# A change to a kernel

A Trainium2 kernel in Tile for eight cores. Each change is traced through the code before it is run; then its result is given, and at the end why.

## The inputs

From the reference program:

~~~python
D_MODEL = 1024
BATCH = 1
SEQ = 512
DEPTH = 2
DEC_BATCH = 1
DEC_SEQ = 256
PAST_LEN = 128
N_META = 16
BLOCK = 128
WINDOW = 128
N_HEADS = 8
N_KV_HEADS = 2
GQA_GROUP = N_HEADS // N_KV_HEADS
HEAD_DIM = 64
Q_DIM = N_HEADS * HEAD_DIM
KV_DIM = N_KV_HEADS * HEAD_DIM
POOL_DIM = D_MODEL // 2
POOL_WINDOWS = (2, 4, 8, 16)
N_POOL_GROUPS = len(POOL_WINDOWS)
POOL_GROUP = POOL_DIM // N_POOL_GROUPS
IN_DIM = Q_DIM + 2 * KV_DIM + POOL_DIM
MIX_DIM = Q_DIM + POOL_DIM
N_FOURIER_GROUPS = 4
FOURIER_GROUP = D_MODEL // N_FOURIER_GROUPS
D_FF = 2816
N_EVEN = (DEPTH + 1) // 2
N_ODD = DEPTH // 2
EPS = 1e-6
NEG_INF = -1e30
kernel_name = "hybrid_bidir_swa_pool_fnet_encoder"
_drawn_inputs = setup_float32
def setup_float32(seed: int = 0) -> dict:
    key = jax.random.key(0)
    ks = jax.random.split(key, 20)
    f32 = jnp.float32
    def nrm(k, shape, scale):
        return jax.random.normal(k, shape, f32) * scale
    def gain(k, shape):
        return 1.0 + 0.02 * jax.random.normal(k, shape, f32)
    return {
        "x_prompt": nrm(ks[0], (BATCH, SEQ, D_MODEL), 1.0),
        "x_sample": nrm(ks[1], (DEC_BATCH, DEC_SEQ, D_MODEL), 1.0),
        "meta_tokens": nrm(ks[2], (N_META, D_MODEL), 1.0),
        "norm_ffn1": gain(ks[3], (DEPTH, D_MODEL)),
        "ffn1_w_gate": nrm(ks[4], (DEPTH, D_MODEL, D_FF), D_MODEL ** -0.5),
        "ffn1_w_up": nrm(ks[5], (DEPTH, D_MODEL, D_FF), D_MODEL ** -0.5),
        "ffn1_w_down": nrm(ks[6], (DEPTH, D_FF, D_MODEL), D_FF ** -0.5),
        "norm_mix": gain(ks[7], (DEPTH, D_MODEL)),
        "w_in_ap": nrm(ks[8], (N_EVEN, D_MODEL, IN_DIM), D_MODEL ** -0.5),
        "attn_sink": nrm(ks[9], (N_EVEN, N_HEADS), 0.5),
        "pool_w": nrm(ks[10], (N_EVEN, N_POOL_GROUPS, POOL_GROUP, POOL_GROUP), POOL_GROUP ** -0.5),
        "pool_scale": gain(ks[11], (N_EVEN, POOL_DIM)),
        "w_out_ap": nrm(ks[12], (N_EVEN, MIX_DIM, D_MODEL), MIX_DIM ** -0.5),
        "w_out_fourier": nrm(ks[13], (N_ODD, D_MODEL, D_MODEL), D_MODEL ** -0.5),
        "norm_ffn2": gain(ks[14], (DEPTH, D_MODEL)),
        "ffn2_w_gate": nrm(ks[15], (DEPTH, D_MODEL, D_FF), D_MODEL ** -0.5),
        "ffn2_w_up": nrm(ks[16], (DEPTH, D_MODEL, D_FF), D_MODEL ** -0.5),
        "ffn2_w_down": nrm(ks[17], (DEPTH, D_FF, D_MODEL), D_FF ** -0.5),
        "norm_final": gain(ks[18], (D_MODEL,)),
    }
def setup_float32(seed=0):
    import zlib
    import numpy as np
    out = dict(_drawn_inputs(seed))
    spreads = {}
    factors = {'norm_ffn1': 5.222,
     'norm_mix': 3.657,
     'attn_sink': 60.352,
     'pool_scale': 5.024,
     'norm_ffn2': 6.078,
     'norm_final': 8.391}
    for name, (base, spread) in spreads.items():
        noise = np.random.default_rng([zlib.crc32(name.encode()), seed]).standard_normal(out[name].shape)
        drawn = base * np.exp(spread * noise) if base else spread * noise
        out[name] = __import__('jax').numpy.asarray(drawn.astype(out[name].dtype))
    for name, factor in factors.items():
        out[name] = (out[name] * factor).astype(out[name].dtype)
    return out
def setup_inputs():
    return {k: jnp.asarray(v).astype(jnp.bfloat16) for k, v in setup_float32(0).items()}
~~~

## The kernel

This version passes the check below. Parts that the changes do not touch are left out, as marked.

~~~python
import math
import ml_dtypes
import numpy as np
import concourse.bass as bass
import concourse.tile as tile
from concourse import mybir
BF = mybir.dt.bfloat16
F32 = mybir.dt.float32
I32 = mybir.dt.int32
AF = mybir.ActivationFunctionType
ALU = mybir.AluOpType
ALL = ("core_a", "core_b", "hbm")
GROUPS = [list(range(8))]
EPS = 1e-6
D = 1024
FF = 352
MT = [(0, 128), (128, 128), (256, 96)]
CH = [
    dict(name="P1", seq=0, pos=0, T=256, tiles=[(0, 128), (128, 128)]),
    dict(name="P2", seq=0, pos=256, T=272, tiles=[(0, 128), (128, 128), (256, 16)]),
    dict(name="S", seq=1, pos=0, T=272, tiles=[(0, 128), (128, 128), (256, 16)]),
]
SEQS = [528, 272]
SEQ_TILES = [[(128 * i, min(128, L - 128 * i)) for i in range((L + 127) // 128)] for L in SEQS]
# ... lines 25 to 39 left out
def _bf(a):
    return np.ascontiguousarray(np.asarray(a, dtype=np.float64).astype(np.float32).astype(ml_dtypes.bfloat16))
def _dft(n, rows, cols, scale, fn):
    k = (np.outer(rows, cols) % n).astype(np.float64)
    return fn(2 * np.pi * k / n) * scale
def _consts():
# ... lines 46 to 51 left out
    c["slopes"] = np.ascontiguousarray(np.tile((2.0 ** -(np.arange(8) + 1.0))[:, None, None], (1, 128, 1)).astype(np.float32))
# ... lines 53 to 57 left out
        nt = len(SEQ_TILES[s])
# ... lines 59 to 63 left out
    nt = sum(len(x) for x in SEQ_TILES)
    pb = np.zeros((8, 128, nt, 144))
    for r in range(8):
        w = (2, 4, 8, 16)[r // 2]
        j = 0
        for s, L in enumerate(SEQS):
            B = np.zeros((L, L))
# ... lines 71 to 82 left out
def kernel(tc, ins, outs):
# ... lines 84 to 86 left out
    def pool(name, bufs, psum=False):
        cm = tc.psum_pool(name=name, bufs=bufs) if psum else tc.sbuf_pool(name=name, bufs=bufs)
        pools.append(cm)
        return cm.__enter__()
    P = pool("persist", 1)
    X = pool("xload", 3)
    W = pool("work", 3)
    W2 = pool("work2", 2)
    PG = pool("pg", 2, True)
    PD = pool("pd", 3, True)
    PM = pool("pm", 1, True)
    def dma(out, in_, eng=None):
        return (eng or nc.sync).dma_start(out=out, in_=in_)
    def load(name, shape, dt, src, eng=None, tag=None):
        t = P.tile(shape, dt, name=name, tag=tag, bufs=3) if tag else P.tile(shape, dt, name=name)
        dma(t[:], src, eng)
        return t
    def x_rows(ch, off, n):
        src = ins["x_prompt"] if ch["seq"] == 0 else ins["x_sample"]
        a = ch["pos"] + off
        parts = []
        if a < 16:
            parts.append((0, 16 - a, ins["meta_tokens"][a:16, :]))
            parts.append((16 - a, n - (16 - a), src[0, 0 : a + n - 16, :]))
        else:
            parts.append((0, n, src[0, a - 16 : a - 16 + n, :]))
        return parts
    xt = {}
    def load_x(ci):
        for ti, (o, n) in enumerate(CH[ci]["tiles"]):
            t = X.tile([128, D], BF, name="xt", tag="xt", bufs=8)
            for p0, pn, src in x_rows(CH[ci], o, n):
                dma(t[p0 : p0 + pn, :], src)
            xt[ci, ti] = t
    wg, wu, wd = {}, {}, {}
    def load_w(f, l, which):
        k = (f, l)
        if which == "g":
            wg[k] = load("wg%d%d" % k, [128, 8, FF], BF, ins["ffn%d_w_gate" % f][l].rearrange("(k p) f -> p k f", p=128), tag="wg")
        elif which == "u":
            wu[k] = load("wu%d%d" % k, [128, 8, FF], BF, ins["ffn%d_w_up" % f][l].rearrange("(k p) f -> p k f", p=128), tag="wu")
        else:
            t = P.tile([128, 3, D], BF, name="wd%d%d" % k, tag="wd", bufs=3)
            src = ins["ffn%d_w_down" % f][l]
            dma(t[:, 0:2, :], src[0:256, :].rearrange("(k p) f -> p k f", p=128))
            dma(t[0:96, 2, :], src[256:352, :])
            wd[k] = t
    ident = P.tile([128, 128], BF, name="ident")
    grow = P.tile([8, 128], BF, name="grow")
    growb = P.tile([9, 128], BF, name="growb")
    gcol = P.tile([128, 17], F32, name="gcol")
    grow1 = P.tile([1, 128], BF, name="grow1")
    gcol1 = P.tile([128, 1], F32, name="gcol1")
    tiny = P.tile([1, 2], F32, name="tiny")
# ... lines 141 to 157 left out
    zeros = P.tile([128, 512], BF, name="zeros")
    nc.vector.memset(zeros[:], 0.0)
    ones = P.tile([128, 1], BF, name="ones")
    nc.vector.memset(ones[:], 1.0)
    hb = [P.tile([128, 8, c["T"] + 4], BF, name="hb" + c["name"]) for c in CH]
    own = [P.tile([128, c["T"] + 4], BF, name="own" + c["name"]) for c in CH]
    send = [P.tile([128, 8, c["T"]], BF, name="send" + c["name"]) for c in CH]
    recv = [P.tile([128, 8, c["T"]], BF, name="recv" + c["name"]) for c in CH]
    h = [P.tile([128, c["T"]], F32, name="h" + c["name"]) for c in CH]
    rbc = [None] * 3
    rtok = [None] * 3
    bg = []
    owner = []
    vt = [P.tile([128, 3], F32, name="v" + c["name"]) for c in CH]
    def drip(n=1):
        for _ in range(min(n, len(bg))):
            bg.pop(0)()
    def flush():
        drip(len(bg))
        del owner[:]
    def merge(old):
        new = bg[:]
        del bg[:]
        while old or new:
            if old:
                bg.append(old.pop(0))
            if new:
                bg.append(new.pop(0))
    def newton(v, r):
        d = {}
        def t(k, dt=F32):
            d[k] = W2.tile([128, 3], dt, name="n" + k, tag="n" + k)
            return d[k]
        def half_step(last):
            def f1():
                y = d["y"]
                nc.vector.tensor_tensor(t("a")[:], y[:], y[:], op=ALU.mult)
            def f2():
                nc.vector.scalar_tensor_tensor(t("b")[:], in0=d["a"][:], scalar=-0.5, in1=v[:], op0=ALU.mult, op1=ALU.mult)
            def f3():
                y = d["y"]
                o = r if last else t("z")
                nc.vector.scalar_tensor_tensor(o[:], in0=d["b"][:], scalar=1.5, in1=y[:], op0=ALU.add, op1=ALU.mult)
                d["y"] = o
            return [f1, f2, f3]
        def g1():
            nc.vector.tensor_single_scalar(t("s", I32)[:], v[:].bitcast(I32), 1, op=ALU.logical_shift_right)
        def g2():
            nc.vector.tensor_scalar(t("y")[:].bitcast(I32), d["s"][:], -1.0, float(0x5F3759DF), op0=ALU.mult, op1=ALU.add)
        return [g1, g2] + half_step(False) + half_step(True)
    def finish_stats(ci):
        owner.append(ci)
        r = W.tile([128, 3], F32, name="rt", tag="rt%d" % ci, bufs=2)
        rh = W.tile([128, 3], BF, name="rh", tag="rh%d" % ci, bufs=2)
        rl = W.tile([128, 3], BF, name="rl", tag="rl%d" % ci, bufs=2)
        rtok[ci] = (r, rh, rl)
        bg.extend(newton(vt[ci], r))
        bg.append(lambda: nc.vector.tensor_copy(rh[:], r[:]))
        bg.append(lambda: nc.vector.tensor_tensor(rl[:], r[:], rh[:], op=ALU.subtract))
    def seed_stats(ci, src):
        bg.append(lambda: nc.vector.tensor_scalar(vt[ci][:], src[:], 1.0 / D, EPS, op0=ALU.mult, op1=ALU.add))
    def prep_gains():
        ps = PM.tile([128, 16], BF, name="psg0", tag="pm")
        nc.tensor.transpose(ps[:, :8], grow[:], ident[:8, :8])
        nc.vector.tensor_copy(gcol[:, :8], ps[:, :8])
    def prep_gains2():
        ps = PM.tile([128, 16], BF, name="psg1", tag="pm")
        nc.tensor.transpose(ps[:, :9], growb[:], ident[:9, :9])
        nc.vector.tensor_copy(gcol[:, 8:17], ps[:, :9])
    sst = [P.tile([128, 3], F32, name="ss" + c["name"]) for c in CH]
    for t in sst:
        nc.vector.memset(t[:], 0.0)
    def pro_square(ci, ti):
        n = CH[ci]["tiles"][ti][1]
        x = xt[ci, ti]
        junk = W2.tile([128, D], BF, name="junk", tag="junk")
        if ci == 2 and ti == 1:
            nc.vector.tensor_tensor_reduce(junk[:n, :], x[:n, :], x[:n, :], 1.0, 0.0, ALU.mult, ALU.add, sst[ci][:n, ti : ti + 1])
        else:
            nc.scalar.activation(junk[:n, :], x[:n, :], AF.Square, accum_out=sst[ci][:n, ti : ti + 1])
    def pro_stats(ci):
        seed_stats(ci, sst[ci])
        finish_stats(ci)
    def pro_transpose(ci, spare=False):
        ch = CH[ci]
        for ti, (o, n) in enumerate(ch["tiles"]):
            x = xt[ci, ti]
            if spare:
                ps = PG.tile([128, 8, 128], BF, name="pst", tag="gu"[ti % 2])
            else:
                ps = PD.tile([128, 8, 128], BF, name="pst", tag="pd")
            for k in range(8):
                nc.tensor.transpose(ps[:, k, :n], x[:n, 128 * k : 128 * k + 128], ident[:n, :n])
            if (ci, ti) != (2, 1):
                nc.vector.tensor_tensor(hb[ci][:, :, o : o + n], ps[:, :, :n], gcol[:, 0:8].unsqueeze(2).broadcast_to([128, 8, n]), op=ALU.mult)
            else:
                for k in range(8):
                    nc.scalar.activation(hb[ci][:, k, o : o + n], ps[:, k, :n], AF.Copy, scale=gcol[:, k : k + 1])
    def pro_resid(ci):
        ch = CH[ci]
        ps2 = PM.tile([128, 512], BF, name="pst2", tag="pm")
        for ti, (o, n) in enumerate(ch["tiles"]):
            nc.tensor.transpose(ps2[:, o : o + n], xt[ci, ti][:n, bass.ds(pid_p * 128, 128)], ident[:n, :n])
        nc.scalar.copy(h[ci][:], ps2[:, : ch["T"]])
    def exchange_rs(ci):
        with tc.collective(replica_groups=GROUPS, shared_outs=[recv[ci][:]], sems=1, stream="c%d" % ci) as cc:
            inc = cc.remote_dma_broadcast_einops(recv[ci][:], send[ci][:], remote_sem=cc.sems[0], rearrange="R p S f -> S p R f")
            cc.wait_inc(cc.sems[0], inc, acquire=[recv[ci][:]])
    def exchange_ag(ci):
        with tc.collective(replica_groups=GROUPS, shared_outs=[hb[ci][:]], sems=1, stream="c%d" % ci) as cc:
            inc = cc.remote_dma_broadcast_einops(hb[ci][:], own[ci][:], remote_sem=cc.sems[0], repeat="R p f -> S p R f")
            cc.wait_inc(cc.sems[0], inc, acquire=[hb[ci][:]])
    relieve = [False]
    def publish1(ci, gain):
        T = CH[ci]["T"]
        sq = W.tile([128, 272], BF, name="sq", tag="sq")
        nc.scalar.activation(sq[:, :T], h[ci][:], AF.Square)
        if relieve[0]:
            nc.scalar.activation(own[ci][:, :T], h[ci][:], AF.Copy, scale=gain)
        else:
            nc.vector.tensor_scalar(own[ci][:, :T], h[ci][:], gain, None, op0=ALU.mult)
        return sq
    def token_sums(tl, sq, dst):
        ps = PM.tile([128, 4], F32, name="pss", tag="pm")
        nt = len(tl)
        full = sum(1 for _, n in tl if n == 128)
        for i, (o, n) in enumerate(tl):
            nc.tensor.matmul(ps[:n, i : i + 1], sq[:, o : o + n], ones[:], start=True, stop=True)
        cp = nc.scalar.copy if relieve[0] else nc.vector.tensor_copy
        cp(dst[:, 0:full], ps[:, :full])
        if full < nt:
            n = tl[-1][1]
            cp(dst[:n, full:nt], ps[:n, full:nt])
    def publish2(ci, sq):
        T = CH[ci]["T"]
        token_sums(CH[ci]["tiles"], sq, own[ci][:, T : T + 4])
        exchange_ag(ci)
    def norm_stats(ci, mix=False):
        T = CH[ci]["T"]
        old = []
        if mix:
            old = bg[:]
            del bg[:]
        else:
            flush()
        sv = W.tile([128, 3], F32, name="nsv", tag="nsv%d" % ci, bufs=2)
        bg.append(lambda: nc.vector.tensor_reduce(sv[:], hb[ci][:, :, T : T + 3].rearrange("p r t -> p t r"), axis=mybir.AxisListType.X, op=ALU.add))
        seed_stats(ci, sv)
        finish_stats(ci)
        merge(old)
    def norm_bc(ci):
        ch = CH[ci]
        if ci in owner:
            flush()
        _, rh, rl = rtok[ci]
        pb = PM.tile([128, 512], F32, name="prb", tag="pm")
        for i, (o, n) in enumerate(ch["tiles"]):
            for j, t in enumerate((rh, rl)):
                nc.tensor.matmul(pb[:, o : o + n], t[:n, i : i + 1].broadcast_to([n, 128]), ident[:n, :n], start=j == 0, stop=j == 1)
        b = W.tile([128, 272], F32, name="rb", tag="rb%d" % ci, bufs=1)
        nc.scalar.copy(b[:, : ch["T"]], pb[:, : ch["T"]])
        rbc[ci] = b
    scl = [0.5] * 3
    def ffn(ci, f, l, late=False, hooks={}, dve_evac=(2, 5), tanh=False):
        scl[ci] = 0.25 if tanh else 0.5
        T = CH[ci]["T"]
        key = (f, l)
        act = W2.tile([128, 3, 272], BF, name="act", tag="act")
        pgs, pus, pds, tg = {}, {}, {}, {}
        def hook(n):
            for fn in hooks.get(n, ()):
                fn()
        def gate(mi):
            m0, mn = MT[mi]
            pgs[mi] = pg = PG.tile([128, 512], F32, name="psg", tag="g")
            for k in range(8):
                nc.tensor.matmul(pg[:mn, :T], wg[key][:, k, m0 : m0 + mn], hb[ci][:, k, :T], start=k == 0, stop=k == 7)
        def up(mi):
            m0, mn = MT[mi]
            pus[mi] = pu = PG.tile([128, 512], F32, name="psu", tag="u")
            for k in range(8):
                nc.tensor.matmul(pu[:mn, :T], wu[key][:, k, m0 : m0 + mn], hb[ci][:, k, :T], start=k == 0, stop=k == 7)
        sg = {}
        def et(mi):
            m0, mn = MT[mi]
            sg[mi] = s = W.tile([128, 272], F32, name="sg", tag="sg")
            t = W.tile([128, 272], F32, name="tg", tag="tg")
            nc.vector.tensor_tensor(t[:mn, :T], pgs[mi][:mn, :T], rbc[ci][:mn, :T], op=ALU.mult)
            drip()
            if tanh:
                tg[mi] = t
                nc.scalar.activation(s[:mn, :T], t[:mn, :T], AF.Tanh, scale=0.5)
            else:
                nc.scalar.activation(s[:mn, :T], t[:mn, :T], AF.Silu)
        def eu(mi):
            m0, mn = MT[mi]
            if tanh:
                u = W.tile([128, 272], F32, name="sg2", tag="sg2")
                nc.vector.scalar_tensor_tensor(u[:mn, :T], in0=sg[mi][:mn, :T], scalar=1.0, in1=tg[mi][:mn, :T], op0=ALU.add, op1=ALU.mult)
                drip()
                sg[mi] = u
            nc.vector.tensor_tensor(act[:mn, mi, :T], pus[mi][:mn, :T], sg[mi][:mn, :T], op=ALU.mult)
            drip()
        def down(m, k0, k1):
            if k0 == 0:
                if m < 3 or m > 4:
                    pds[m] = PD.tile([128, 512], F32, name="psd", tag="pd")
                else:
                    pds[m] = PG.tile([128, 512], F32, name="psd", tag="gu"[m - 3])
            for ki in range(k0, k1):
                kn = MT[ki][1]
                nc.tensor.matmul(pds[m][:, :T], wd[key][:kn, ki, 128 * m : 128 * m + 128], act[:kn, ki, :T], start=ki == 0, stop=ki == 2)
        def evac(m):
            if m in dve_evac:
                nc.vector.tensor_copy(send[ci][:, m, :], pds[m][:, :T])
                drip()
            else:
                nc.scalar.copy(send[ci][:, m, :], pds[m][:, :T])
        gate(0)
        if not late:
            norm_bc(ci)
        hook("g0")
        up(0)
        if late:
            hook("p1")
            gate(1)
            hook("p2")
# ... lines 385 to 418 left out
    def reduce_a(ci):
        T = CH[ci]["T"]
        a = W2.tile([128, 4, 272], BF, name="ra", tag="ra", bufs=1)
        nc.vector.tensor_tensor(a[:, :, :T], recv[ci][:, 0:4, :], recv[ci][:, 4:8, :], op=ALU.add)
        drip()
        b = W2.tile([128, 2, 272], BF, name="rb2", tag="rb2", bufs=1)
        nc.vector.tensor_tensor(b[:, :, :T], a[:, 0:2, :T], a[:, 2:4, :T], op=ALU.add)
        drip()
        half[ci] = b
    def reduce_steps(ci):
        T = CH[ci]["T"]
        st = {}
        def s0():
            st["a"] = a = W2.tile([128, 4, 272], BF, name="ra", tag="ra", bufs=1)
            nc.vector.tensor_tensor(a[:, :, :T], recv[ci][:, 0:4, :], recv[ci][:, 4:8, :], op=ALU.add)
            drip()
        def s1():
            st["b"] = b = W2.tile([128, 2, 272], BF, name="rb2", tag="rb2", bufs=1)
            nc.vector.tensor_tensor(b[:, :, :T], st["a"][:, 0:2, :T], st["a"][:, 2:4, :T], op=ALU.add)
            drip()
        def s2():
            st["c"] = c = W2.tile([128, 272], F32, name="rc", tag="rc", bufs=1)
            nc.vector.tensor_tensor(c[:, :T], st["b"][:, 0, :T], st["b"][:, 1, :T], op=ALU.add)
            drip()
        def s3():
            st["d"] = d = W2.tile([128, 272], F32, name="rd", tag="rd", bufs=1)
            nc.vector.scalar_tensor_tensor(d[:, :T], in0=st["c"][:, :T], scalar=scl[ci], in1=rbc[ci][:, :T], op0=ALU.mult, op1=ALU.mult)
            drip()
        def s4():
            nc.vector.tensor_tensor(h[ci][:], h[ci][:], st["d"][:, :T], op=ALU.add)
            drip()
        return s0, s1, s2, s3, s4
    def reduce_b(ci, kind):
        T = CH[ci]["T"]
        b = half[ci]
        c = W2.tile([128, 272], F32, name="rc", tag="rc", bufs=1)
        nc.vector.tensor_tensor(c[:, :T], b[:, 0, :T], b[:, 1, :T], op=ALU.add)
        drip()
        if kind == "ffn":
            d = W2.tile([128, 272], F32, name="rd", tag="rd", bufs=1)
# ... lines 459 to 465 left out
    w_in = P.tile([128, 8, 256], BF, name="w_in")
    w_o = P.tile([128, 8, 128], BF, name="w_o")
    w_pg = P.tile([128, 4, 128], BF, name="w_pg")
    wpl = P.tile([128, 4, 128], BF, name="wpl")
    wplT = P.tile([128, 4, 128], BF, name="wplT")
    negd = P.tile([128, 384], BF, name="negd")
    bias = P.tile([128, 384], F32, name="abias")
    slp1 = P.tile([128, 1], F32, name="slp1")
    sinkb = P.tile([128, 1], BF, name="sinkb")
    sink = P.tile([128, 1], F32, name="sink")
    poolb = P.tile([128, 8, 144], BF, name="poolb")
    sbufs = [P.tile([128, 385], F32, name="s_%d" % i) for i in range(3)]
# ... lines 478 to 491 left out
    def prep_mixer():
        pg1 = PD.tile([128, 2], BF, name="pg1", tag="pd")
        nc.tensor.transpose(pg1[:, 0:1], grow1[:], ident[:1, :1])
        nc.vector.tensor_copy(gcol1[:], pg1[:, 0:1])
        nc.vector.tensor_scalar(bias[:], negd[:], slp1[:], None, op0=ALU.mult)
        nc.vector.tensor_scalar(sink[:], sinkb[:], -1.0, None, op0=ALU.mult)
        for s in sbufs:
            nc.vector.tensor_copy(s[:, 384:385], sink[:])
        pt = PD.tile([128, 4, 128], BF, name="wplT", tag="pd")
        for g in range(4):
            nc.tensor.transpose(pt[:, g, :], wpl[:, g, :], ident[:])
        nc.vector.tensor_tensor(wplT[:], pt[:], gcol[:, G_PS : G_PS + 4].unsqueeze(2).broadcast_to([128, 4, 128]), op=ALU.mult)
    def prep_mixer2():
        for hf in range(2):
            pw = PD.tile([128, 4, 128], F32, name="pwc", tag="pd")
            for q in range(4):
                r = 4 * hf + q
                nc.tensor.matmul(pw[64:128, q, :], wplT[:, r // 2, 64 * (r % 2) : 64 * (r % 2) + 64], w_pg[:, r // 2, :], start=True, stop=True)
            nc.scalar.copy(w_o[64:128, 4 * hf : 4 * hf + 4, :], pw[64:128])
    qT = [P.tile([64, L], BF, name="qT%d" % s) for s, L in enumerate(SEQS)]
    kT = [P.tile([64, L], BF, name="kT%d" % s) for s, L in enumerate(SEQS)]
    vu = [[P.tile([128, 128], BF, name="vu%d_%d" % (s, i)) for i in range(len(SEQ_TILES[s]))] for s in range(2)]
    mixT = [P.tile([128, c["T"]], BF, name="mixT" + c["name"]) for c in CH]
    def in_proj(ci):
# ... lines 516 to 518 left out
        def qk():
            st["pq"] = pq = PD.tile([128, 512], F32, name="pqk", tag="pd")
            for k in range(8):
                nc.tensor.matmul(pq[:, :T], w_in[:, k, 0:128], hb[ci][:, k, :T], start=k == 0, stop=k == 7)
        def v(i):
            o, n = ch["tiles"][i]
            st["v", i] = pv = PD.tile([128, 512], F32, name="pvu", tag="pd")
            for k in range(8):
                nc.tensor.matmul(pv[:n, :128], hb[ci][:, k, o : o + n], w_in[:, k, 128:256], start=k == 0, stop=k == 7)
        def ve(i):
            o, n = ch["tiles"][i]
            nc.scalar.activation(vu[s][(pos + o) // 128][:n, :], st["v", i][:n, :128], AF.Copy, scale=rtok[ci][0][:n, i : i + 1])
        def qke():
            pq = st["pq"]
            nc.vector.scalar_tensor_tensor(qT[s][:, pos : pos + T], in0=pq[0:64, :T], scalar=-0.125, in1=rbc[ci][0:64, :T], op0=ALU.mult, op1=ALU.mult)
            drip()
            nc.vector.tensor_tensor(kT[s][:, pos : pos + T], pq[64:128, :T], rbc[ci][64:128, :T], op=ALU.mult)
            drip()
        return qk, v, ve, qke
    class Attn:
        def __init__(self, s, i):
            self.s, self.i = s, i
            L = SEQS[s]
            self.q0, self.qn = SEQ_TILES[s][i]
            self.k0, self.k1 = max(0, self.q0 - 128), min(L, self.q0 + 256)
            self.kn = self.k1 - self.k0
            self.lo = 384 - self.kn
            self.kts = [j for j in range(len(SEQ_TILES[s])) if self.k0 <= SEQ_TILES[s][j][0] < self.k1]
        def score_pe(self):
            s, qn = self.s, self.qn
            self.ps = PG.tile([128, 512], F32, name="pqk2", tag="g")
            nc.tensor.matmul(self.ps[:qn, : self.kn], qT[s][:, self.q0 : self.q0 + qn], kT[s][:, self.k0 : self.k1], start=True, stop=True)
        def score(self, sb):
            qn, lo = self.qn, self.lo
            c0 = self.k0 - (self.q0 - 128)
            m = W.tile([128, 1], F32, name="am", tag="am")
            nc.vector.tensor_tensor_reduce(sb[:qn, lo:384], self.ps[:qn, : self.kn], bias[:qn, c0 : c0 + self.kn], 1.0, sink[:qn, :], ALU.add, ALU.min, m[:qn, :])
            drip()
            self.pe = W.tile([128, 385], BF, name="ape", tag="ape")
            self.den = W.tile([128, 1], F32, name="aden", tag="aden")
            nc.scalar.activation(self.pe[:qn, lo:385], sb[:qn, lo:385], AF.Exp, bias=m[:qn, :], scale=-1.0, accum_out=self.den[:qn, :])
        def normalize(self):
            qn, lo = self.qn, self.lo
            rec = W.tile([128, 1], F32, name="arec", tag="arec")
            nc.vector.reciprocal(rec[:qn, :], self.den[:qn, :])
            drip()
            self.pn = W.tile([128, 384], BF, name="apn", tag="apn")
            nc.vector.tensor_scalar(self.pn[:qn, lo:384], self.pe[:qn, lo:384], rec[:qn, :], None, op0=ALU.mult)
            drip()
        def flip(self):
            s, qn = self.s, self.qn
            pt = PM.tile([128, 3, 128], BF, name="apt", tag="pm")
            self.pT = W.tile([128, 3, 128], BF, name="apT", tag="apT")
            for a, j in enumerate(self.kts):
                ko, kk = SEQ_TILES[s][j]
                c = self.lo + ko - self.k0
                nc.tensor.transpose(pt[:kk, a, :qn], self.pn[:qn, c : c + kk], ident[:qn, :qn])
            nf = sum(1 for j in self.kts if SEQ_TILES[s][j][1] == 128)
            if nf:
                nc.scalar.copy(self.pT[:, :nf, :qn], pt[:, :nf, :qn])
            if nf < len(self.kts):
                kk = SEQ_TILES[s][self.kts[-1]][1]
                nc.scalar.copy(self.pT[:kk, nf, :qn], pt[:kk, nf, :qn])
        def mix(self):
            s, i, qn, q0 = self.s, self.i, self.qn, self.q0
            self.po = po = PG.tile([128, 512], F32, name="apo", tag="u")
            base = 0 if s == 0 else len(SEQ_TILES[0])
            srcs = [(i, 8, 0, qn)]
            if i > 0:
                srcs.append((i - 1, 136, 0, min(8, qn)))
            if i + 1 < len(SEQ_TILES[s]):
                srcs.append((i + 1, 0, qn - 8, 8))
            for a, (j, b0, o0, w) in enumerate(srcs):
                kk = SEQ_TILES[s][j][1]
# ... lines 593 to 596 left out
        def put(self):
            ci = 2 if self.s else (0 if self.i < 2 else 1)
            q0 = self.q0 - CH[ci]["pos"]
            nc.scalar.copy(mixT[ci][:, q0 : q0 + self.qn], self.po[:, : self.qn])
    def mix_ag(ci):
        with tc.collective(replica_groups=GROUPS, shared_outs=[recv[ci][:]], sems=1, stream="c%d" % ci) as cc:
            inc = cc.remote_dma_broadcast_einops(recv[ci][:], mixT[ci][:], remote_sem=cc.sems[0], repeat="R p f -> S p R f")
            cc.wait_inc(cc.sems[0], inc, acquire=[recv[ci][:]])
    def out_proj(ci):
        T = CH[ci]["T"]
        pf = PD.tile([128, 512], F32, name="pso", tag="pd")
        for r in range(8):
            nc.tensor.matmul(pf[:, :T], w_o[:, r, :], recv[ci][:, r, :], start=r == 0, stop=r == 7)
        nc.vector.tensor_tensor(h[ci][:], h[ci][:], pf[:, :T], op=ALU.add)
        drip()
    wf = P.tile([128, 8, 128], BF, name="wf")
    dftf = P.tile([128, 2, 2, 256], BF, name="dftf")
    dftl = [P.tile([128, len(SEQ_TILES[s]), 2, L], BF, name="dftl%d" % s) for s, L in enumerate(SEQS)]
    wcs = P.tile([128, 8, 256], BF, name="wcs")
    ftok = [[P.tile([128, 256], BF, name="ft%d_%d" % (s, i)) for i in range(len(SEQ_TILES[s]))] for s in range(2)]
    def gate_tile(t):
        v = t[:].rearrange("p a b -> p (a b)") if len(t.shape) == 3 else t[:].rearrange("p a b c -> p (a b c)")
        nc.vector.memset(v[0:1, 0:1], 0.0)
    def load_wf():
        gate_tile(wf)
        gate_tile(dftf)
        dma(wf[:], ins["w_out_fourier"][0].rearrange("(k p) f -> p k f", p=128))
        dma(dftf[:], cst["dftf"][:, :, :, :])
    def load_dft(s):
        gate_tile(dftl[s])
        dma(dftl[s][:], cst["dftl%d" % s][:, :, :, :])
    def prep_fourier(cs, m):
        wv = wf[:].rearrange("p (g k) f -> p g k f", k=2)
        ov = wcs[:].rearrange("p (g m) f -> p g m f", m=2)
        pw = PD.tile([128, 4, 128], F32, name="pwf", tag="pd")
        for k in range(2):
            nc.tensor.matmul(pw[:], dftf[:, cs, k, 128 * m : 128 * m + 128], wv[:, :, k, :], start=k == 0, stop=k == 1)
        nc.scalar.copy(ov[:, :, m, 128 * cs : 128 * cs + 128], pw[:])
    def fourier1(ci):
        ch = CH[ci]
        s, pos = ch["seq"], ch["pos"]
        flush()
        for i, (o, n) in enumerate(ch["tiles"]):
            pf = PG.tile([128, 512], F32, name="pf1", tag="g" if i % 2 else "u")
            for k in range(8):
                nc.tensor.matmul(pf[:n, :256], hb[ci][:, k, o : o + n], wcs[:, k, :], start=k == 0, stop=k == 7)
            nc.scalar.activation(ftok[s][(pos + o) // 128][:n, :], pf[:n, :256], AF.Copy, scale=rtok[ci][0][:n, i : i + 1])
    def fourier2(ci):
        ch = CH[ci]
        T, s, pos = ch["T"], ch["seq"], ch["pos"]
        pf = PD.tile([128, 512], F32, name="pf2", tag="pd")
        nt = len(SEQ_TILES[s])
        for i, (o, n) in enumerate(SEQ_TILES[s]):
            for cs in range(2):
                nc.tensor.matmul(pf[:, :T], ftok[s][i][:n, 128 * cs : 128 * cs + 128], dftl[s][:n, i, cs, pos : pos + T], start=i == 0 and cs == 0, stop=i == nt - 1 and cs == 1)
        nc.vector.tensor_tensor(h[ci][:], h[ci][:], pf[:, :T], op=ALU.add)
    fins = [[(16, 128), (144, 112)], [(0, 128), (128, 128), (256, 16)], [(16, 128), (144, 128)]]
    finw = [260, 388, 276]
    fin = [P.tile([128, w], BF, name="fin%d" % i) for i, w in enumerate(finw)]
    finall = [hb[0], P.tile([128, 8, finw[1]], BF, name="fina1"), hb[2]]
    def fin_init():
        for ci in range(3):
            nc.gpsimd.memset(fin[ci][:], 0.0)
    def fin_pub(ci, sq):
        tl = fins[ci]
        nt = len(tl)
        pt = PD.tile([128, 512], BF, name="pft", tag="pd")
        for i, (o, n) in enumerate(tl):
            nc.tensor.transpose(pt[:n, 128 * i : 128 * i + 128], own[ci][:, o : o + n], ident[:])
        full = sum(1 for _, n in tl if n == 128)
        nc.scalar.copy(fin[ci][:, : 128 * full], pt[:, : 128 * full])
        if full < nt:
            n = tl[-1][1]
            nc.scalar.copy(fin[ci][:n, 128 * full : 128 * nt], pt[:n, 128 * full : 128 * nt])
        token_sums(tl, sq, fin[ci][:, 128 * nt : 128 * nt + 4])
        with tc.collective(replica_groups=GROUPS, shared_outs=[finall[ci][:]], sems=1, stream="c%d" % ci) as cc:
            inc = cc.remote_dma_broadcast_einops(finall[ci][:], fin[ci][:], remote_sem=cc.sems[0], repeat="R p f -> S p R f")
            cc.wait_inc(cc.sems[0], inc, acquire=[finall[ci][:]])
    identf = P.tile([128, 128], F32, name="identf")
    gfin = P.tile([128, 128], BF, name="gfin")
    facc = P.tile([128, 2], F32, name="facc")
    def fin_init2():
        nc.vector.memset(facc[:], 0.0)
        nc.vector.memset(gfin[0:1, 0:1], 0.0)
        dma(gfin[:], ins["norm_final"][:].rearrange("(o p) -> o p", o=1).broadcast_to([128, 128]))
        nc.scalar.copy(identf[:], ident[:])
    halves = [fins[0][0], fins[0][1]]
    FW = 130
    def flat(t, a, n, w):
        return t[:].rearrange("p a b -> p (a b)")[:, a : a + n * w].rearrange("p (a b) -> p a b", a=n)
    hs = [flat(send[0], 0, 8, 128), flat(send[0], 1024, 8, 112)]
    hr = [flat(recv[0], 0, 8, 128), flat(recv[0], 1024, 8, 112)]
    hf = [fin[0][:, 0:FW], fin[0][:, FW : 2 * FW]]
    ha = [flat(hb[0], 0, 8, FW), flat(hb[0], 8 * FW, 8, FW)]
    ptl = {}
    def ffn_last(f, l, hooks):
        ci = 0
        T = CH[ci]["T"]
        c0 = halves[0][0]
        key = (f, l)
        act = W2.tile([128, 3, 272], BF, name="act", tag="act")
        pgs, pus, sg = {}, {}, {}
        def hook(n):
            for fn in hooks.get(n, ()):
                fn()
        def proj(w, mi, tag, d):
            m0, mn = MT[mi]
            d[mi] = p = PG.tile([128, 512], F32, name="psl", tag=tag)
            for k in range(8):
                nc.tensor.matmul(p[:mn, c0:T], w[key][:, k, m0 : m0 + mn], hb[ci][:, k, c0:T], start=k == 0, stop=k == 7)
        def et(mi):
            mn = MT[mi][1]
            s = W.tile([128, 272], F32, name="sg", tag="sg")
            t = W.tile([128, 272], F32, name="tg", tag="tg")
            nc.vector.tensor_tensor(t[:mn, c0:T], pgs[mi][:mn, c0:T], rbc[ci][:mn, c0:T], op=ALU.mult)
            drip()
            nc.scalar.activation(s[:mn, c0:T], t[:mn, c0:T], AF.Silu)
            sg[mi] = s
        def es(mi):
            mn = MT[mi][1]
            u = W.tile([128, 272], F32, name="sg2", tag="sg2")
            nc.vector.scalar_tensor_tensor(u[:mn, c0:T], in0=sg[mi][:mn, c0:T], scalar=0.5, in1=rbc[ci][:mn, c0:T], op0=ALU.mult, op1=ALU.mult)
            drip()
            sg[mi] = u
        def eu(mi):
            mn = MT[mi][1]
            nc.vector.tensor_tensor(act[:mn, mi, c0:T], pus[mi][:mn, c0:T], sg[mi][:mn, c0:T], op=ALU.mult)
            drip()
        def down(p, q, a, k0, k1):
            o, n = halves[a]
            for j in range(4):
                m = 4 * q + j
                for ki in range(k0, k1):
                    kn = MT[ki][1]
                    nc.tensor.matmul(p[:, j, :n], wd[key][:kn, ki, 128 * m : 128 * m + 128], act[:kn, ki, o : o + n], start=ki == 0 and j == 0, stop=ki == 2 and j == 3)
        def evac(p, q, a):
            n = halves[a][1]
            (nc.vector.tensor_copy if q else nc.scalar.copy)(hs[a][:, 4 * q : 4 * q + 4, :], p[:, :, :n])
        proj(wg, 0, "g", pgs)
        norm_bc(ci)
        hook("g0")
        proj(wu, 0, "u", pus)
        et(0)
        es(0)
        eu(0)
        proj(wg, 1, "g", pgs)
        hook("m0")
        proj(wu, 1, "u", pus)
        et(1)
        hook("u1")
        es(1)
        eu(1)
        hook("m1")
        proj(wg, 2, "g", pgs)
        et(2)
        hook("e2")
        es(2)
        hook("g2")
        proj(wu, 2, "u", pus)
        eu(2)
        hook("m2")
        pd = {(0, q): PD.tile([128, 4, 128], F32, name="pdl", tag="pd") for q in range(2)}
        down(pd[0, 0], 0, 0, 0, 2)
        down(pd[0, 1], 1, 0, 0, 2)
        for a in range(2):
            if a:
                pd[1, 0] = PD.tile([128, 4, 128], F32, name="pdl", tag="pd")
                pd[1, 1] = PG.tile([128, 4, 128], F32, name="pdl", tag="g")
            for q in range(2):
                down(pd[a, q], q, a, 0 if a else 2, 3)
                evac(pd[a, q], q, a)
            with tc.collective(replica_groups=GROUPS, shared_outs=[hr[a]], sems=1, stream="c%d" % (2 * a)) as cc:
                inc = cc.remote_dma_broadcast_einops(hr[a], hs[a], remote_sem=cc.sems[0], rearrange="R p S f -> S p R f")
                cc.wait_inc(cc.sems[0], inc, acquire=[hr[a]])
            hook("d%d" % a)
        for a in range(2):
            o, n = halves[a]
            ptl[a] = PG.tile([128, 512], F32, name="ptl", tag="u")
            nc.tensor.matmul(ptl[a][:n, :128], h[0][:, o : o + n], identf[:], start=True, stop=False)
    def fin_half(a):
        o, n = halves[a]
        pt = ptl[a]
        for r in range(8):
            nc.tensor.matmul(pt[:n, :128], hr[a][:, r, :], ident[:], start=False, stop=r == 7)
        j = W2.tile([128, D], BF, name="junk", tag="junk")
        nc.scalar.activation(j[:n, :128], pt[:n, :128], AF.Square, accum_out=facc[:n, a : a + 1])
        nc.vector.tensor_tensor(hf[a][:n, 0:128], pt[:n, :128], gfin[:n, :], op=ALU.mult)
        nc.vector.tensor_copy(hf[a][:, 128:129], facc[:, a : a + 1])
        with tc.collective(replica_groups=GROUPS, shared_outs=[ha[a]], sems=1, stream="c%d" % (2 * a)) as cc:
            inc = cc.remote_dma_broadcast_einops(ha[a], hf[a], remote_sem=cc.sems[0], repeat="R p f -> S p R f")
            cc.wait_inc(cc.sems[0], inc, acquire=[ha[a]])
    def out_half(a):
        o, n = halves[a]
        sv = W.tile([128, 1], F32, name="hsv", tag="hsv%d" % a, bufs=1)
        vv = W.tile([128, 1], F32, name="hvv", tag="hvv%d" % a, bufs=1)
        rt = W.tile([128, 1], F32, name="hrt", tag="hrt%d" % a, bufs=1)
        r = W.tile([128, 1], F32, name="hr", tag="hr%d" % a, bufs=1)
        nc.vector.tensor_reduce(sv[:], ha[a][:, :, 128:129].rearrange("p r t -> p t r"), axis=mybir.AxisListType.X, op=ALU.add)
        nc.vector.tensor_scalar(vv[:], sv[:], 1.0 / D, EPS, op0=ALU.mult, op1=ALU.add)
        nc.scalar.activation(rt[:], vv[:], AF.Sqrt)
        nc.vector.reciprocal(r[:], rt[:])
        ot = X.tile([128, D], BF, name="ot", tag="xt", bufs=8)
        dst = ot[:n].rearrange("p (r f) -> p r f", r=8)
        src = ha[a][:n, :, 0:128]
        nc.scalar.activation(dst[:, 6:8], src[:, 6:8], AF.Copy, scale=r[:n])
        nc.vector.tensor_scalar(dst[:, 0:6], src[:, 0:6], r[:n], None, op0=ALU.mult)
        dma(outs[0][0, o - 16 : o - 16 + n, :], ot[:n])
    def fin_stats(ci, last=False):
        nt = len(fins[ci])
        r = W.tile([128, 3], F32, name="rf", tag="rf%d" % ci, bufs=1)
        sv = W.tile([128, 3], F32, name="fsv", tag="fsv%d" % ci, bufs=1)
        rtok[ci] = (r, None, None)
        flush()
        part = finall[ci][:, :, 128 * nt : 128 * nt + nt]
        bg.append(lambda: nc.vector.tensor_reduce(sv[:, :nt], part.rearrange("p r t -> p t r"), axis=mybir.AxisListType.X, op=ALU.add))
        if last:
            bg.append(lambda: nc.vector.tensor_scalar(vt[ci][:, :nt], sv[:, :nt], 1.0 / D, EPS, op0=ALU.mult, op1=ALU.add))
            rt = W.tile([128, 3], F32, name="frt", tag="frt%d" % ci, bufs=1)
            bg.append(lambda: nc.scalar.activation(rt[:, :nt], vt[ci][:, :nt], AF.Sqrt))
            bg.append(lambda: nc.vector.reciprocal(r[:, :nt], rt[:, :nt]))
        else:
            bg.append(lambda: nc.vector.tensor_scalar(vt[ci][:, :nt], sv[:, :nt], 1.0 / D, EPS, op0=ALU.mult, op1=ALU.add))
            bg.extend(newton(vt[ci], r))
    def fin_out(ci, engs):
        flush()
        for i, (o, n) in enumerate(fins[ci]):
            ot = X.tile([128, D], BF, name="ot", tag="xt", bufs=8)
            dst = ot[:n].rearrange("p (r f) -> p r f", r=8)
            src = finall[ci][:n, :, 128 * i : 128 * i + 128]
            sc = rtok[ci][0][:n, i : i + 1]
            if engs[i] == "v":
                nc.vector.tensor_scalar(dst, src, sc, None, op0=ALU.mult)
            elif engs[i] == "s":
                nc.scalar.activation(dst[:, 5:8], src[:, 5:8], AF.Copy, scale=sc)
                nc.vector.tensor_scalar(dst[:, 0:5], src[:, 0:5], sc, None, op0=ALU.mult)
            else:
                nc.scalar.activation(dst, src, AF.Copy, scale=sc)
            a0 = CH[ci]["pos"] + o - 16
            dma(outs[CH[ci]["seq"]][0, a0 : a0 + n, :], ot[:n])
    def pub(ci, kind, gain):
        st = {}
        def b():
            reduce_b(ci, "ffn" if kind == "fin" else kind)
        def c():
            st["sq"] = publish1(ci, gain)
        def d():
            publish2(ci, st["sq"])
        def e():
            fin_pub(ci, st["sq"])
        return (lambda: reduce_a(ci)), b, c, (e if kind == "fin" else d)
    def col(i):
        return gcol[:, i : i + 1]
    def later(f, l, q):
        def go():
# ... lines 851 to 853 left out
            tile_ = P.tile([128, w, D if q == "d" else FF], BF, name="%s%d%d" % (t, f, l), tag=t, bufs=3)
# ... lines 855 to 865 left out
    def steady(prev, kind, gain, nxt, load=(), extra={}):
        hk = {}
        if prev is not None:
            a, b, c, d = pub(prev, kind, gain)
            hk = {"u1": [a] + list(load), "g2": [b], "m2": [c], "d1": [d]}
        if nxt is not None:
            hk["u0"] = [lambda: norm_stats(nxt)]
        for k, v in extra.items():
            hk[k] = hk.get(k, []) + v
        return hk
    def table(fn):
        nc.scalar.activation(tiny[:, 1:2], tiny[:, 0:1], fn)
    def warm(n):
        ps = PM.tile([128, 512], F32, name="pwarm", tag="pm")
        for _ in range(n):
            nc.tensor.matmul(ps[:], zeros[:, 0:128], zeros[:], start=True, stop=True)
    A = [Attn(0, i) for i in range(5)] + [Attn(1, i) for i in range(3)]
    turn = {t: k for k, t in enumerate((5, 6, 7, 4, 3, 2, 1, 0))}
    def seq(*fns):
        def go():
            for f in fns:
                f()
        return go
    def S(t):
        return lambda: A[t].score(sbufs[turn[t] % 3])
    def K(t):
        return lambda: A[t].score_pe()
    def Z(t):
        return lambda: A[t].normalize()
    def F(t):
        return lambda: A[t].flip()
    def N(t):
        return seq(A[t].normalize, A[t].flip)
    def hot(n):
        def go():
            for _ in range(n):
                ps = PD.tile([128, 512], F32, name="phot", tag="pd")
                nc.tensor.matmul(ps[:], zeros[:, 0:128], zeros[:], start=True, stop=True)
        return go
    def M(t):
        return lambda: A[t].mix()
    def U(t):
        return lambda: A[t].put()
    def NS(ci):
        return lambda: norm_stats(ci)
    def NB(ci):
        return lambda: norm_bc(ci)
    def MA(ci):
        return lambda: mix_ag(ci)
    def mixed(ci, first, gain):
        st = {}
        def c():
            st["sq"] = publish1(ci, gain)
        return (lambda: first(ci)), c, (lambda: publish2(ci, st["sq"]))
    def early(prev, kind, gain, extra={}, last="g2"):
        a, b, c, d = pub(prev, kind, gain)
        hk = {"u0": [a], "m0": [b], "u1": [c], last: [d]}
        for k, v in extra.items():
            hk[k] = hk.get(k, []) + v
        return hk
    def run():
# ... lines 927 to 946 left out
        for q in (3, 4, 7):
            hk["d%d" % q] = [lambda: drip(2)]
        ffn(1, 1, 0, late=True, hooks=hk)
        fin_init()
# ... lines 951 to 957 left out
        ffn(0, 1, 0, tanh=True, dve_evac=(), hooks={
            "g0": [qk, NB(2), qke], "u0": vs + [K(5), a], "m0": [S(5), K(6), b],
            "u1": [Z(5), S(6), c, load_wf], "m1": [F(5), K(7), Z(6), S(7)],
            "g2": [F(6), M(5), U(5), d, Z(7)], "m2": [M(6), U(6), F(7)],
            "d1": [M(7), U(7), MA(2)], "d2": [NS(1), drip], "d3": [lambda: drip(2)], "d4": [lambda: drip(2), prep_mixer2],
            "d5": [lambda: drip(2)], "d6": [lambda: drip(2)]})
        a, b, c, d = pub(0, "ffn", col(G_MIX[0]))
        qk1, v1, ve1, qke1 = ip[1]
# ... lines 966 to 984 left out
        Z(3)()
        hot(2)()
        M(4)()
        U(4)()
        F(3)()
        b()
        c()
        hot(2)()
        M(3)()
        U(3)()
        norm_stats(2)
        d()
        hot(2)()
        qk0, v0, ve0, qke0 = ip[0]
        vs0 = [f for i in range(2) for f in (lambda i=i: v0(i), lambda i=i: ve0(i))]
        ffn(2, 2, 0, late=True, tanh=True, dve_evac=(), hooks={
            "g0": [lambda: norm_stats(0, mix=True)], "u0": [qk0], "m0": [NB(0), qke0] + vs0 + [K(2)], "u1": [S(2)],
            "m1": [K(1), S(1), Z(2)],
            "g2": [F(2), K(0), S(0), Z(1)], "m2": [M(2), U(2), MA(1), F(1), Z(0)],
            "d1": [M(1), U(1), F(0)], "d3": [M(0), U(0), MA(0)], "d6": [o[1], oc[1]], "d7": [od[1]]})
        relieve[0] = False
        table(AF.Silu)
        prep_fourier(*pieces[0])
        prep_fourier(*pieces[1])
# ... lines 1009 to 1014 left out
        od[0]()
        flush()
        prep_fourier(*pieces[3])
        b()
        c()
        ffn(1, 2, 0, late=True, hooks={
            "u1": [d, later(1, 1, "g"), later(1, 1, "u")], "m1": [NS(0)]})
        ffn(0, 2, 0, hooks=steady(1, "ffn", gcol1[:], 2, load=[later(1, 1, "d"), later(2, 1, "g")]))
        ffn(2, 1, 1, hooks=steady(0, "ffn", gcol1[:], 1, load=[later(2, 1, "u")]))
        ffn(1, 1, 1, hooks=steady(2, "ffn", col(G_MIX[1]), 0, load=[lambda: load_dft(1), later(2, 1, "d")]))
        f2, fc, fd = zip(*[mixed(c, fourier2, col(G_F2[1])) for c in range(3)])
        ffn(0, 1, 1, hooks=early(1, "ffn", col(G_MIX[1]), extra={
            "g0": [NS(2)], "u1": [lambda: load_dft(0)], "m1": [lambda: fourier1(2)], "m2": [f2[2], fc[2]],
            "d0": [fd[2]], "d3": [NS(1)]}))
        fourier1(1)
        norm_stats(2)
        a, b, c, d = pub(0, "ffn", col(G_MIX[1]))
        ffn(2, 2, 1, late=True, hooks={
            "g0": [a, b, c, fin_init2], "u0": [d], "g2": [NS(0)], "m2": [lambda: fourier1(0)],
            "d1": [f2[1], fc[1]], "d3": [f2[0], fd[1]], "d5": [fc[0]]})
        fd[0]()
        norm_stats(1)
        hot(4)()
        a, b, c, d = pub(2, "fin", col(G_FIN))
        ffn(1, 2, 1, late=True, hooks={"p1": [flush], "p2": [a], "u0": [b], "m0": [c], "u1": [NS(0)], "d0": [d]})
        r0, r1, r2, r3, r4 = reduce_steps(1)
        a, b, c, e = pub(1, "fin", col(G_FIN))
        ffn_last(2, 1, {
            "m0": [lambda: fin_stats(2)], "u1": [r0], "m1": [r1], "e2": [r2], "m2": [r3, r4, c],
            "d1": [e, lambda: fin_out(2, "vv"), lambda: table(AF.Sqrt)]})
        hot(3)()
        fin_half(0)
        fin_half(1)
        fin_stats(1, last=True)
        fin_out(1, "vvv")
        out_half(0)
        out_half(1)
    ET = mybir.EngineType
    with tc.manual_schedule(engines={ET.PE, ET.Activation, ET.DVE}):
        run()
    for cm in reversed(pools):
        cm.__exit__(None, None, None)
~~~

## The check

Each version is built for the chip and then run in the instruction-level simulator with its race detector on. The run must end, and the outputs must be finite and agree with the reference within bounds. A version can fail by a data race, a semaphore race, a deadlock, NaN or inf, wrong values, a read of memory that it has not written, or a refusal by the build. The simulator fills memory that was never written with NaN and refuses most reads of bytes that still belong to an earlier tile. Tile gives a tile its slot at its first write; tiles of one tag take their slots in the order in which the code first writes them, while other ready work may be reordered; a deadlock over slots is found when the kernel is built. The race detector takes semaphore waits and drains, with what follows from them, as order. Queue order serves between TensorE's matmuls and transposes, except in the row-tile case below; on another engine it does not order a compute instruction's write after an earlier compute instruction's read, whatever the distance. It also counts as data races, when nothing orders them, two engines on one PSUM bank and 32-partition quadrant, reads included; two matmuls from different row tiles of one tiling mode into one bank and quadrant; and two Pool instructions in which different Q7 cores both read or both write the same 16 partitions, the cores being counted from each operand's start partition. A wait on an engine's compute instruction covers its earlier compute instructions. Most reads of SBUF or PSUM bytes last written under another tensor's name are refused, padding included.

## Change 1, to the kernel above

~~~diff
--- before.py
+++ after.py
@@ -280,11 +280,12 @@
     def token_sums(tl, sq, dst):
         ps = PM.tile([128, 4], F32, name="pss", tag="pm")
         nt = len(tl)
-        full = sum(1 for _, n in tl if n == 128)
+        n0 = tl[0][1]
+        full = sum(1 for _, n in tl if n == n0)
         for i, (o, n) in enumerate(tl):
             nc.tensor.matmul(ps[:n, i : i + 1], sq[:, o : o + n], ones[:], start=True, stop=True)
         cp = nc.scalar.copy if relieve[0] else nc.vector.tensor_copy
-        cp(dst[:, 0:full], ps[:, :full])
+        cp(dst[:n0, 0:full], ps[:n0, :full])
         if full < nt:
             n = tl[-1][1]
             cp(dst[:n, full:nt], ps[:n, full:nt])
@@ -650,7 +651,7 @@
             for cs in range(2):
                 nc.tensor.matmul(pf[:, :T], ftok[s][i][:n, 128 * cs : 128 * cs + 128], dftl[s][:n, i, cs, pos : pos + T], start=i == 0 and cs == 0, stop=i == nt - 1 and cs == 1)
         nc.vector.tensor_tensor(h[ci][:], h[ci][:], pf[:, :T], op=ALU.add)
-    fins = [[(16, 128), (144, 112)], [(0, 128), (128, 128), (256, 16)], [(16, 128), (144, 128)]]
+    fins = [[(16, 128), (144, 112)], [(0, 91), (91, 91), (182, 90)], [(16, 128), (144, 128)]]
     finw = [260, 388, 276]
     fin = [P.tile([128, w], BF, name="fin%d" % i) for i, w in enumerate(finw)]
     finall = [hb[0], P.tile([128, 8, finw[1]], BF, name="fina1"), hb[2]]
@@ -663,15 +664,16 @@
         pt = PD.tile([128, 512], BF, name="pft", tag="pd")
         for i, (o, n) in enumerate(tl):
             nc.tensor.transpose(pt[:n, 128 * i : 128 * i + 128], own[ci][:, o : o + n], ident[:])
-        full = sum(1 for _, n in tl if n == 128)
-        nc.scalar.copy(fin[ci][:, : 128 * full], pt[:, : 128 * full])
+        n0 = tl[0][1]
+        full = sum(1 for _, n in tl if n == n0)
+        nc.scalar.copy(fin[ci][:n0, : 128 * full], pt[:n0, : 128 * full])
         if full < nt:
             n = tl[-1][1]
             nc.scalar.copy(fin[ci][:n, 128 * full : 128 * nt], pt[:n, 128 * full : 128 * nt])
         token_sums(tl, sq, fin[ci][:, 128 * nt : 128 * nt + 4])
-        with tc.collective(replica_groups=GROUPS, shared_outs=[finall[ci][:]], sems=1, stream="c%d" % ci) as cc:
-            inc = cc.remote_dma_broadcast_einops(finall[ci][:], fin[ci][:], remote_sem=cc.sems[0], repeat="R p f -> S p R f")
-            cc.wait_inc(cc.sems[0], inc, acquire=[finall[ci][:]])
+        with tc.collective(replica_groups=GROUPS, shared_outs=[finall[ci][:n0]], sems=1, stream="c%d" % ci) as cc:
+            inc = cc.remote_dma_broadcast_einops(finall[ci][:n0], fin[ci][:n0], remote_sem=cc.sems[0], repeat="R p f -> S p R f")
+            cc.wait_inc(cc.sems[0], inc, acquire=[finall[ci][:n0]])
     identf = P.tile([128, 128], F32, name="identf")
     gfin = P.tile([128, 128], BF, name="gfin")
     facc = P.tile([128, 2], F32, name="facc")
@@ -737,6 +739,7 @@
         hook("g0")
         proj(wu, 0, "u", pus)
         et(0)
+        hook("x0")
         es(0)
         eu(0)
         proj(wg, 1, "g", pgs)
@@ -803,19 +806,20 @@
         dma(outs[0][0, o - 16 : o - 16 + n, :], ot[:n])
     def fin_stats(ci, last=False):
         nt = len(fins[ci])
+        n0 = fins[ci][0][1]
         r = W.tile([128, 3], F32, name="rf", tag="rf%d" % ci, bufs=1)
         sv = W.tile([128, 3], F32, name="fsv", tag="fsv%d" % ci, bufs=1)
         rtok[ci] = (r, None, None)
         flush()
-        part = finall[ci][:, :, 128 * nt : 128 * nt + nt]
-        bg.append(lambda: nc.vector.tensor_reduce(sv[:, :nt], part.rearrange("p r t -> p t r"), axis=mybir.AxisListType.X, op=ALU.add))
+        part = finall[ci][:n0, :, 128 * nt : 128 * nt + nt]
+        bg.append(lambda: nc.vector.tensor_reduce(sv[:n0, :nt], part.rearrange("p r t -> p t r"), axis=mybir.AxisListType.X, op=ALU.add))
         if last:
-            bg.append(lambda: nc.vector.tensor_scalar(vt[ci][:, :nt], sv[:, :nt], 1.0 / D, EPS, op0=ALU.mult, op1=ALU.add))
+            bg.append(lambda: nc.vector.tensor_scalar(vt[ci][:n0, :nt], sv[:n0, :nt], 1.0 / D, EPS, op0=ALU.mult, op1=ALU.add))
             rt = W.tile([128, 3], F32, name="frt", tag="frt%d" % ci, bufs=1)
-            bg.append(lambda: nc.scalar.activation(rt[:, :nt], vt[ci][:, :nt], AF.Sqrt))
-            bg.append(lambda: nc.vector.reciprocal(r[:, :nt], rt[:, :nt]))
+            bg.append(lambda: nc.scalar.activation(rt[:n0, :nt], vt[ci][:n0, :nt], AF.Sqrt))
+            bg.append(lambda: nc.vector.reciprocal(r[:n0, :nt], rt[:n0, :nt]))
         else:
-            bg.append(lambda: nc.vector.tensor_scalar(vt[ci][:, :nt], sv[:, :nt], 1.0 / D, EPS, op0=ALU.mult, op1=ALU.add))
+            bg.append(lambda: nc.vector.tensor_scalar(vt[ci][:n0, :nt], sv[:n0, :nt], 1.0 / D, EPS, op0=ALU.mult, op1=ALU.add))
             bg.extend(newton(vt[ci], r))
     def fin_out(ci, engs):
         flush()
@@ -1040,9 +1044,10 @@
         r0, r1, r2, r3, r4 = reduce_steps(1)
         a, b, c, e = pub(1, "fin", col(G_FIN))
         ffn_last(2, 1, {
-            "m0": [lambda: fin_stats(2)], "u1": [r0], "m1": [r1], "e2": [r2], "m2": [r3, r4, c],
-            "d1": [e, lambda: fin_out(2, "vv"), lambda: table(AF.Sqrt)]})
-        hot(3)()
+            "g0": [lambda: fin_stats(2), lambda: drip(4)], "x0": [lambda: drip(4)], "m0": [flush],
+            "u1": [r0, lambda: fin_out(2, "aa")], "m1": [r1], "e2": [r2], "m2": [r3, r4],
+            "d0": [c], "d1": [e, lambda: table(AF.Sqrt)]})
+        hot(2)()
         fin_half(0)
         fin_half(1)
         fin_stats(1, last=True)
~~~

### Trace

1. Hunks in order.
   - `token_sums`: counts tiles equal to the first size `n0` and limits the first copy to `:n0` rows.
   - `fins[1]`: becomes (0,91), (91,91), (182,90).
   - `fin_pub`: same `n0` rule on `fin`/`pt`; the gather covers `finall[ci][:n0]` and `fin[ci][:n0]`.
   - `ffn_last`: new hook point "x0" after `et(0)`.
   - `fin_stats`: `sv`, `vt`, `rt`, `r` limited to `:n0` rows.
   - `run`: `fin_stats(2)` moves to "g0" with drips, `fin_out(2, "aa")` to "u1", `c` to "d0"; `hot(3)` becomes `hot(2)`.

2. `token_sums` from `publish2`. `CH` tiles are 128,128 or 128,128,16, so n0=128 and full=2. `cp(dst[:128, 0:2], ps[:128, :2])` is the former copy, and the 16-row copy is untouched. Nothing alters on that path.

3. `token_sums` from `fin_pub(1)`. The matmuls write ps[:91,0], ps[:91,1] and ps[:90,2]. The copies read ps[:91,:2] and, with n=90 and full=2, ps[:90,2:3]. Is any unwritten PSUM read? Each read rectangle equals what was written. Each matmul is a complete group with start and stop, so clearing the bank's bits for a later column loses no data. The Trainium skill's PSUM page says the clear touches bits and not data.

4. Stationary slices start at elements 91 and 182, bytes 182 and 364. Is an odd element start legal? The Trainium skill's SBUF page requires a start at a multiple of the element size, 2 bytes for bf16. 182 and 364 both qualify. The slices end at 182+90=272=T, inside `sq` (272 wide) and inside `own` (276 wide, of which 0:272 is written by `publish1`).

5. Transposes in `fin_pub(1)`: outputs pt[:91,0:128], pt[:91,128:256], pt[:90,256:384]. Could the odd count hit the paired 2-byte writes of a PE transpose? The odd number is the partition count. The free run is 128 elements starting at bytes 0, 256 and 512, so by the Trainium skill's PSUM page every pair fills an aligned word. The bank holds 512 bf16 in 1 KiB. The copies read pt[:91,:256] and pt[:90,256:384], both written.

6. The sent rows of `fin[1]`: partitions 0..90, columns 0..387. Columns 0:256 and 384:386 are written for 91 rows; 256:384 and 386 for 90 rows. That leaves partition 90 of columns 256:384 and 386, and column 387 everywhere. `fin_init` does `nc.gpsimd.memset(fin[ci][:], 0.0)` over the whole tile, so these are zeros under the same name. No unwritten bytes travel.

7. Receive side. `finall[1]` is [128,8,388]; rows 0..90 are written by the gather. `part` reads [:91, :, 384:387], inside them. `sv[:91,:3]` and then `vt[1][:91,:3]` follow. At partition 90, column 2, the sum is 0, so vt = EPS and the square root and reciprocal stay finite. `fin_out` reads r[:91,0:1], r[:91,1:2], r[:90,2:3] and src rows :91,:91,:90, all written. Rows 91..127 of `finall[1]` are never read in the printed lines.

8. Does the gather with 91 partitions complete? The increment is whatever the call returns as `inc`, and the wait takes that value, so the two agree however many engines carry it. Source and destination both have 91 partitions in dim 0. The builder's own conditions on that call are not printed.

9. Output rows for chunk 1: a0 = 256+0-16 = 240 through 331, then 331 to 422, then 422 to 512. `out_half` covers 0..128 and 128..240. Together they give 0..512, each once. The DMA destination rows match `ot[:n]`.

10. `fin_stats(2)` at "g0". n0=128, nt=2. Columns 2 of `vt[2]` and of `newton` tiles: `vt[2]` column 2 keeps the value from earlier `seed_stats`, which wrote all three columns. The list gets 1 reduce + 1 scale + 8 Newton steps = 10 closures. `fin_stats` flushes first, and `norm_bc(0)` has just run, so chunk 0's `rh`/`rl` are already consumed in order. `drip(4)` leaves 6, `et(0)` drips 1, "x0" drips 4, `es(0)` the last, and `flush` at "m0" finds nothing. The final Newton step writes `r` before "u1".

11. Is the "g0" reduce able to block for ever? It needs the gather issued by `d` at "d0" of `ffn(1, 2, 1, ...)`, whose PE, ACT and DVE producers all stand earlier in their queues on every core. The DVE may stall, and PE then waits on PG slots, but no step of that gather depends on `ffn_last`. No cycle closes.

12. `finall[2]` is `hb[2]` itself. Could something overwrite it between gather and `fin_out(2)`? Printed later collectives target `recv[1]`, `hr`, `finall[1]` and `ha` on `hb[0]`. None touches `hb[2]`, and the read has moved earlier, not later.

13. `fin_out(2, "aa")` takes the else branch: `nc.scalar.activation(dst, src, AF.Copy, scale=sc)` with dst and src [128,8,128] bf16 in SBUF and sc [128,1] fp32. The "s" branch used the same form on three groups. The `ot` tiles take tag "xt" in the order chunk 2, chunk 1, halves, as before: 2+3+2=7 of 8 slots. On ACT they sit after `et(1)`'s Silu and before `et(2)`'s; their input `r` depends only on earlier DVE work.

14. `c` at "d0". `r3` and `r4` ran at "m2", so `h[1]` is final when `publish1(1)` squares it. `st["sq"]` is set before `e` at "d1", since `hook("d%d" % a)` runs a=0 first. `own[1]`'s earlier readers belong to prior gathers, and Tile orders the write behind them. `relieve[0]` was reset to False, so DVE writes `own`.

15. PSUM slots at "d1": `pft` is the fourth "pd" tile after pd[0,0], pd[0,1], pd[1,0]; pd[0,0] has been evacuated by ACT at a=0. `hot(2)` merely takes one "pd" tile fewer. `table(AF.Sqrt)` still comes after all Silu, so only the speed of table loads could vary.

16. Weighing: slices, row coverage, zero padding, hook order and slots all agree. The riskiest new access is the 91-row gather, where partition 90 of the third tile is not written by `fin_pub`; `nc.gpsimd.memset(fin[ci][:], 0.0)` closes it. Remaining doubt lies in an unseen builder condition on an odd partition count. The forecast is that the version passes.

Verdict before the run: it passes the check (chance of passing: 88 in 100).

### Result

The version passed the check.

## Why change 1 passed

A near version read memory that it had not written, or went out of bounds:

~~~text
concourse.bass_interp.WorkerFailure: Worker process crashed during simulation: 2 (exit code 1), 4 (exit code 1), 5 (exit code 1), 6 (exit code 1), 7 (exit code 1), 8 (exit code 1)
Worker 2 raised RuntimeError: Attempt to read data for sbuf tensor fina1_232 (id: 92) accessed memory that's partially uninitialized
(The other workers' errors are in this exception's `raised`, and on stderr.)
~~~

From that version to this one:

~~~diff
--- before.py
+++ after.py
@@ -807,17 +807,18 @@
     def fin_stats(ci, last=False):
         nt = len(fins[ci])
+        n0 = fins[ci][0][1]
         r = W.tile([128, 3], F32, name="rf", tag="rf%d" % ci, bufs=1)
         sv = W.tile([128, 3], F32, name="fsv", tag="fsv%d" % ci, bufs=1)
         rtok[ci] = (r, None, None)
         flush()
-        part = finall[ci][:, :, 128 * nt : 128 * nt + nt]
-        bg.append(lambda: nc.vector.tensor_reduce(sv[:, :nt], part.rearrange("p r t -> p t r"), axis=mybir.AxisListType.X, op=ALU.add))
+        part = finall[ci][:n0, :, 128 * nt : 128 * nt + nt]
+        bg.append(lambda: nc.vector.tensor_reduce(sv[:n0, :nt], part.rearrange("p r t -> p t r"), axis=mybir.AxisListType.X, op=ALU.add))
         if last:
-            bg.append(lambda: nc.vector.tensor_scalar(vt[ci][:, :nt], sv[:, :nt], 1.0 / D, EPS, op0=ALU.mult, op1=ALU.add))
+            bg.append(lambda: nc.vector.tensor_scalar(vt[ci][:n0, :nt], sv[:n0, :nt], 1.0 / D, EPS, op0=ALU.mult, op1=ALU.add))
             rt = W.tile([128, 3], F32, name="frt", tag="frt%d" % ci, bufs=1)
-            bg.append(lambda: nc.scalar.activation(rt[:, :nt], vt[ci][:, :nt], AF.Sqrt))
-            bg.append(lambda: nc.vector.reciprocal(r[:, :nt], rt[:, :nt]))
+            bg.append(lambda: nc.scalar.activation(rt[:n0, :nt], vt[ci][:n0, :nt], AF.Sqrt))
+            bg.append(lambda: nc.vector.reciprocal(r[:n0, :nt], rt[:n0, :nt]))
         else:
-            bg.append(lambda: nc.vector.tensor_scalar(vt[ci][:, :nt], sv[:, :nt], 1.0 / D, EPS, op0=ALU.mult, op1=ALU.add))
+            bg.append(lambda: nc.vector.tensor_scalar(vt[ci][:n0, :nt], sv[:n0, :nt], 1.0 / D, EPS, op0=ALU.mult, op1=ALU.add))
             bg.extend(newton(vt[ci], r))
     def fin_out(ci, engs):
~~~

The place most easily broken is the receive side of the 91-row gather. `finall[1]` is a separate tile, `fina1`, and its only printed writer is the collective with `shared_outs=[finall[ci][:n0]]`. With `fins[1]` at (0, 91), (91, 91), (182, 90), that writes rows 0 to 90 and leaves rows 91 to 127 unwritten.

The line that keeps it right is `part = finall[ci][:n0, :, 128 * nt : 128 * nt + nt]`, with the reduce, the scale, the square root and the reciprocal all cut to `:n0`. The near version took `finall[ci][:, :, ...]` over 128 rows. Its message names `fina1_232` as "partially uninitialized", which fits exactly that read. The deciding rule is in the message and the check: a DVE read of memory never written is refused. In the kernel before change 1 the gather filled all 128 rows, so the full-height read was safe there.

The rows that are read all have data. Partition 90 of the third tile is not written by the copies in `fin_pub`, but `nc.gpsimd.memset(fin[ci][:], 0.0)` put zeros there, so its sum is 0 and `vt` is EPS. `fin_out` reads 91, 91 and 90 rows, and the output rows 240 to 331, 331 to 422 and 422 to 512 meet without gap.

On a chip. No chip run of this version is shown, and a pass in the simulator leaves that open.

The trace in hindsight. The forecast was right. Step 7 decided it: rows 0 to 90 written, `part` read as `[:91, :, 384:387]`, rows 91 to 127 left alone. Step 6 supplied the zeros at partition 90. Recounts agree: 10 closures run out as 4, 1, 4 and 1; the output rows add to 512; `pft` is the fourth "pd" tile of its run, with 3 slots.

Step 5 has one false phrase: "The bank holds 512 bf16 in 1 KiB". The tile is 1 KiB; the bank is 2 KiB, or 1024 bf16. Its conclusion stands.

The result settles the doubt of steps 8 and 16: the builder takes a gather over 91 partitions. Steps 11, 12 and 14 lean partly on left-out lines of `ffn` and `run`.

To carry over. When a gather is cut to fewer partitions, check every later read of the receiving tile, statistics included, for the same row limit, and check that the sender's ragged last tile is padded by an earlier write.
